# A change to a kernel

A Trainium2 kernel in raw Bass. Each change is traced through the code before it is run; then its result is given, and at the end why.

## The inputs

From the reference program:

~~~python
D_MODEL = 1024
BATCH = 1
SEQ = 256
DEPTH = 2
CHUNK = 64
HEAD_DIM = 64
N_HEADS_ATTN = 8
N_IDX_HEADS = 4
IDX_DIM = 64
TOPK_MAX = 256
Q_BLOCK = 64
N_HEADS_RET = 4
N_HEADS_MLSTM = 4
CONV_WIDTH = 4
ROPE_THETA = 10000.0
N_EXPERTS = 16
N_GROUPS = 4
EXPERTS_PER_GROUP = N_EXPERTS // N_GROUPS
TOP_K_EXPERTS = 2
D_FF_EXPERT = 256
LN_EPS = 1e-5
MIX_ATTN = N_HEADS_ATTN * HEAD_DIM
MIX_RET = N_HEADS_RET * HEAD_DIM
MIX_MLSTM = N_HEADS_MLSTM * HEAD_DIM
D_MIX = MIX_ATTN + MIX_RET + MIX_MLSTM
DEEPNORM_ALPHA = (2.0 * DEPTH) ** 0.25
DEEPNORM_BETA = (8.0 * DEPTH) ** -0.25
SPLIT_SIZES = (
    MIX_ATTN, MIX_ATTN, MIX_ATTN,
    N_IDX_HEADS * IDX_DIM, IDX_DIM, N_IDX_HEADS,
    MIX_RET, MIX_RET, MIX_RET, MIX_RET,
    MIX_MLSTM, MIX_MLSTM, MIX_MLSTM, MIX_MLSTM,
    N_HEADS_MLSTM, N_HEADS_MLSTM,
)
IN_PROJ_WIDTH = sum(SPLIT_SIZES)
SPLIT_OFFSETS = tuple(int(v) for v in np.cumsum((0,) + SPLIT_SIZES)[:-1])
SPLIT_POINTS = SPLIT_OFFSETS[1:]
BLOCK = 128
def setup_inputs(seed=0):
    out = dict(first_inputs(seed))
    for name, value in second_inputs(seed + 1).items():
        if name != "x":
            out[name + "_2"] = value
    return out
def setup_inputs(seed=0):
    import zlib
    import numpy as np
    out = dict(_drawn_inputs(seed))
    spreads = {}
    factors = {'i_bias': 64.0,
     'conv_b': 4.193,
     'lam_k1_2': 5.04,
     'lam_q2_2': 3.417,
     'lam_k2_2': 3.135,
     'gmlp_ln_b_2': 5.255,
     'swa_sinks_2': 4.212,
     'g_ple_gate_2': 4.403}
    for name, (base, spread) in spreads.items():
        noise = np.random.default_rng([zlib.crc32(name.encode()), seed]).standard_normal(out[name].shape)
        drawn = base * np.exp(spread * noise) if base else spread * noise
        out[name] = __import__('jax').numpy.asarray(drawn.astype(out[name].dtype))
    for name, factor in factors.items():
        out[name] = (out[name] * factor).astype(out[name].dtype)
    return out
~~~

## The kernel

This version passes the check below. Parts that the changes do not touch are left out, as marked.

~~~python
from contextlib import ExitStack
import concourse.bass as bass
from concourse import mybir
import numpy as np
F32 = mybir.dt.float32
F32R = mybir.dt.float32r
I32 = mybir.dt.int32
U32 = mybir.dt.uint32
ALU = mybir.AluOpType
ACT = mybir.ActivationFunctionType
AX = mybir.AxisListType
P = 128
D = 1024
SEQ = 256
TT = SEQ // P
KT = D // P
# ... lines 17 to 37 left out
NE = 16
NG = 4
EG = NE // NG
FE = 256
# ... lines 42 to 55 left out
DENSE = 2
BLOCKS = [(2, 3)] + [tuple(range(b * EG, b * EG + EG)) for b in range(1, NG + 1)]
NB = len(BLOCKS)
NU = BLOCKS[-1][-1] + 1
SLOTS = NB * P
def block_of(n):
    return n // EG
def next_features(n):
    return 1 if n == BLOCKS[0][0] else block_of(n) + 1 if 0 < block_of(n) < NB - 1 and n % EG == 1 else None
# ... lines 65 to 76 left out
EARLY_K = 1
# ... lines 78 to 92 left out
def ring_order():
    order = []
    for l, s in enumerate(FIRST):
        names = {0: "ada0 ada1 ada2 ada3 idx aq ada4 ak ada5 av ada6 mqk ada7 mvo rqk ada8 ada9 rvg wo0 wo1",
                 1: "idx aq ada4 ak ada5 av ada6 mqk ada7 mvo rqk ada8 ada9 rvg wo0 wo1"}[l].split()
        for n in range(NU):
            names.append(f"gu{n}")
# ... lines 100 to 102 left out
    for s in SECOND:
        order += [(s, n) for n in ["avcv", "aq", "ak", "buv", "cqk", "wo0", "wo1"]]
        order += [(s, f"gu{e}") for e in range(NF)] + [(s, "pg0"), (s, "pg1")]
# ... lines 106 to 111 left out
def first_down_order():
    return [(s, f"dn{n}") for s in FIRST for n in range(DENSE, NU)]
def transfers(stage, name):
    if name.startswith("gu") or name == "idx" or (stage[0] == "b" and name == "avcv"):
        return 2
    return 7 if stage[0] == "b" and name == "cqk" else 1
B_ADA, LN_MIX_G, LN_MIX_B, LN_FFN_G, LN_FFN_B = 0, 96, 112, 128, 144
G_MIX, G_FFN, G_PLE, B_SP, CONV_W, CONV_B = 160, 176, 192, 208, 216, 248
# ... lines 120 to 126 stand in the diff
C1 = {"decay": 0, "causal": NR * 384, "vis": NR * 384 + 256}
C1_W = NR * 384 + 256 + TT * SEQ
C2 = {"dist": 0, "wdist": TT * SEQ}
C2_W = 2 * TT * SEQ
def constants():
    p = np.arange(P)[:, None]
    j = np.arange(SEQ)[None, :]
    shared = np.zeros((P, C_SHARED), np.float32)
    shared[:, CONST["ident"]:CONST["ident"] + P] = np.eye(P)
    shared[:, CONST["invf"]:CONST["invf"] + HALF] = np.float32(10000.0) ** (
        -np.arange(HALF, dtype=np.float32) / np.float32(HALF))
    shared[:, CONST["first4"]:CONST["first4"] + NG] = np.arange(NG, 0, -1)
    shared[:, CONST["first16"]:CONST["first16"] + NE] = np.arange(NE, 0, -1)
    shared[:, CONST["before"]:CONST["before"] + P] = p < np.arange(P)[None, :]
# ... lines 141 to 146 stand in the diff
        decay = np.where(j >= p, np.exp(np.maximum(j - p, 0) * log_gamma), 0.0) * HD ** -0.5
        c1[:, h * 384:h * 384 + 256] = decay
        c1[:, h * 384 + 256:h * 384 + 384] = decay[:, :P]
    c1[:, C1["causal"]:C1["causal"] + SEQ] = np.where(j >= p, 0.0, -BIG)
    c2 = np.zeros((P, C2_W), np.float32)
    for t in range(TT):
        q = t * P + p
        c1[:, C1["vis"] + t * SEQ:C1["vis"] + (t + 1) * SEQ] = np.where(j < (q // 64 + 1) * 64, 0.0, -BIG)
        dist = np.abs(q - j)
        c2[:, t * SEQ:(t + 1) * SEQ] = dist
        c2[:, C2["wdist"] + t * SEQ:C2["wdist"] + (t + 1) * SEQ] = np.where(dist <= 128, dist, BIG)
    rows = np.zeros((NR, NR, P), np.float32)
    for h in range(NR):
        rows[h, h, :] = -1.0
    lam = np.array([[0.8 - 0.6 * np.exp(-0.3 * l), 0.2 + 0.6 * np.exp(-0.3 * l)] for l in range(DEPTH)], np.float32)
    return {"c_shared": shared, "c_first": c1, "c_second": c2, "c_rows": rows, "c_lam": lam}
class Done:
# ... lines 164 to 168 left out
    def step(self, name=None, stage=None):
        self.n += 1
        if name is not None:
            self.also(name, stage)
        return 1
# ... lines 174 to 177 left out
    def of(self, stage, name):
        return self.known[stage, name] if self.known else 1
    def at(self, by, name):
        return self.of(by.stage, name)
    def now(self):
        return self.n
class Ring:
    def __init__(self, sems, slots, order):
        self.sems, self.slots, self.order = sems, slots, order
        self.place = {key: c for c, key in enumerate(order)}
        self.count, total = {}, [0] * slots
        for c, (stage, name) in enumerate(order):
            total[c % slots] += 16 * transfers(stage, name)
            self.count[stage, name] = total[c % slots]
    def slot(self, stage, name):
        return self.place[stage, name] % self.slots
    def sem(self, stage, name):
        return self.sems[self.slot(stage, name)]
    def level(self, stage, name):
        return self.count[stage, name]
    def earlier(self, stage, name):
        c = self.place[stage, name] - self.slots
        return self.order[c] if c >= 0 else None
def program(nc, ins, out, known):
    ctx = ExitStack()
    with ctx:
# ... lines 204 to 212 left out
        slots_x = nc.dram_tensor("slots_x", (SLOTS, D), F32).ap()
        slots_y = nc.dram_tensor("slots_y", (SLOTS, D), F32).ap()
        slots_gate = nc.dram_tensor("slots_gate", (SLOTS, EG), F32).ap()
# ... lines 216 to 233 left out
        ex, ex_parts = sb_parts("ex", [P, 3, TT * FE])
        sact = ex[:, 0, :].rearrange("p (t f) -> p t f", t=TT)
        hid = ex[:, 1, :].rearrange("p (t f) -> p t f", t=TT)
        hidT = ex_parts[:, 2, :].rearrange("p (t f n) -> p t f n", t=TT, f=FE // P)
        prm = ex[:, 1, 0:2 * P].rearrange("p (a n) -> p a n", a=2)
        small = sb("small", [P, SMALL])
# ... lines 240 to 262 left out
        psum = ctx.enter_context(nc.psum_tensor("psum", [P, 8, N], F32))
        tensor_done, vector_done, scalar_done = sem("tensor_done"), sem("vector_done"), sem("scalar_done")
# ... lines 265 to 276 left out
        xg_landed, slot_gates_landed = sem("xg_landed"), sem("slot_gates_landed")
# ... lines 278 to 280 left out
        T = Done(tensor_done, known.get("T"))
        V = Done(vector_done, known.get("V"))
        A = Done(scalar_done, known.get("A"))
        S = Done(None, known.get("S"))
# ... lines 285 to 324 left out
        def take(name, reader, bank=None, pair=False):
            if bank is None:
                bank = turn[0] + (turn[0] % 2 if pair else 0)
                bank %= 6
                turn[0] = (bank + (2 if pair else 1)) % 6
            banks = (bank, bank + 1) if pair else (bank,)
            for done, stage, mark in dict.fromkeys(on_bank[b] for b in banks if b in on_bank):
                pe.wait_ge(done.sem, done.of(stage, mark))
            for b in banks:
                on_bank[b] = (reader, T.stage, ("read", name))
            bank_of[T.stage, name] = (bank, pair)
            return psum[:, bank:bank + 2, :] if pair else psum[:, bank, :]
        def bank(E, name):
            b, pair = bank_of[E.stage, name]
            return psum[:, b:b + 2, :] if pair else psum[:, b, :]
# ... lines 340 to 358 left out
        grow = ex.rearrange("p a n -> p (a n)").rearrange("p (r n) -> p r n", r=6)
# ... lines 360 to 374 left out
        own = ex[:, 1, 0:TT * P].rearrange("p (t n) -> p t n", t=TT)
        by_token = ex[:, 0, 0:SEQ]
        restart()
        w_hi = [buf(KT, N, of=arena_parts) for _ in range(2)]
        d_hi = [buf(FE // P, D, of=arena_parts) for _ in range(2)]
        hidT_lo = buf(TT, FE // P, P, of=arena_parts)
        assert used[0] <= tail, (used[0], tail)
        used[0] = free
        dense_hid = buf(DENSE, TT, FE)
        at_d = 2 * KT * N
        f_slots = [dring[:, i] for i in range(DS)] + [arena[:, at_d + i * FE // P * D:at_d + (i + 1) * FE // P * D].rearrange("p (f n) -> p f n", n=D) for i in range(FS - DS)]
        at_T = at_d + (FS - DS) * FE // P * D
# ... lines 387 to 392 stand in the diff
        y2m = arena[:, 2 * KT * N:2 * KT * N + TT * D].rearrange("p (t n) -> p t n", t=TT)
        used[0] = tail
        h_hi = (o_cat_parts[:, :, :].rearrange("p t (k n) -> p t k n", n=P),
                buf(TT, KT, P, of=arena_parts))
        h_hi3 = arena_parts[:, 2 * KT * N:2 * KT * N + TT * D].rearrange("p (t k n) -> p t k n", t=TT, n=P)
# ... lines 398 to 409 left out
        scores, biased, bmask, onehot, sel, gate = (sc(TT * NE) for _ in range(6))
        pairs, gsum, key4, t2 = sc(8 * 6), sc(8), sc(8), sc(TT)
        place, gate4, slot_gates, many, over_group = sc(8), sc(TT * EG), sc(NB * EG), sc(NG), sc(1)
# ... lines 413 to 418 left out
        c8 = ex[0:KT, 0, 0:P]
# ... lines 420 to 430 left out
        def transposed(tag, src, t, at, ready=None):
            lower, upper = take((tag, t, 0), V, at), take((tag, t, 1), A, at + 1)
            for k in (4, 5, 6, 7, 0, 1, 2, 3):
                if ready is not None and k % 4 == 0:
                    pe.wait_ge(vector_done, V.at(T, (*ready, k // 4)))
                last = nc.tensor.transpose((upper if k >= 4 else lower)[:, k % 4 * P:(k % 4 + 1) * P],
# ... lines 437 to 456 left out
        def token_product(ps, t, w, n, ks=range(KT)):
# ... lines 458 to 476 left out
        def transposed_parts(tag, src, t, at, before, mark):
            halves = [take((tag, t, h), V, at + h) for h in range(2)]
            pe.wait_ge(vector_done, V.of(before, mark))
# ... lines 480 to 483 left out
        def upper_product(ps, hi, t, name, w_of, rest, started=True):
# ... lines 485 to 525 left out
        def pe_experts(ne, stage):
            hi = h_hi[stage[0] == "b"]
            def gu(e, t, ks=range(KT)):
                if t:
                    pe.wait_ge(vector_done, V.at(T, ("hid", e - 1, 1)))
# ... lines 531 to 536 left out
                last.then_inc(tensor_done, T.step((f"gu{t}", e)))
            def tr(e, t):
                pe.wait_ge(vector_done, V.at(T, ("hid", e, t)))
# ... lines 540 to 565 left out
        def pe_first(l):
# ... lines 567 to 612 left out
            if l == 0:
                pe.wait_ge(vector_done, V.of("start", "cact"))
# ... lines 615 to 654 left out
                last.then_inc(tensor_done, T.step((name, "T", t)))
# ... lines 656 to 674 left out
            def gates_T():
                pe.wait_ge(vector_done, V.at(T, ("gates", 1)))
# ... lines 677 to 865 left out
            def router():
                ps = take("router", A, 4)
                for k in range(KT):
                    o = ps[:, 0:SEQ].rearrange("p (t n) -> p t n", t=TT)
                    nc.tensor.matmul(o, wr_hi_parts[:, k * NE:k * NE + P], h_hi[0][:, :, k, :], start=k == 0, stop=False)
                    nc.tensor.matmul(ps[:, 0:SEQ], wr_hi_parts[:, k * NE:k * NE + P], h_lo[:, k, :], start=False, stop=False)
                    last = nc.tensor.matmul(o, wr_parts[:, k * NE:k * NE + P], h_hi[0][:, :, k, :], start=False, stop=k == KT - 1)
# ... lines 873 to 890 left out
            for t in range(TT):
                last = nc.tensor.transpose(ps[:, t * NE:(t + 1) * NE], scoresT[:, t * P:(t + 1) * P], ident[0:NE, 0:NE])
            last.then_inc(tensor_done, T.step("scores"))
            first_half_gu(stage, 1, range(4)).then_inc(tensor_done, T.step(("gu", 0)))
            def ranks():
                pe.wait_ge(vector_done, V.at(T, "groups"))
                ps = take("ranks", V, 3)
                before = cshared[:, CONST["before"]:CONST["before"] + P]
                all_of = ones[:, 0:P]
                nc.tensor.matmul(ps[:, 0:NG], before, gsum[:, 0:NG], start=True, stop=True)
                nc.tensor.matmul(ps[:, NG:2 * NG], before, gsum[:, NG:2 * NG], start=True, stop=False)
                nc.tensor.matmul(ps[:, NG:2 * NG], all_of, gsum[:, 0:NG], start=False, stop=True)
                nc.tensor.matmul(ps[:, 2 * NG:3 * NG], all_of, gsum[:, 0:NG], start=True, stop=False)
                nc.tensor.matmul(ps[:, 2 * NG:3 * NG], all_of, gsum[:, NG:2 * NG], start=False, stop=True).then_inc(tensor_done, T.step("ranks"))
# ... lines 905 to 916 stand in the diff
                    if k % 4 == 0:
                        pe.wait_ge(vector_done, V.at(T, ("parts", n, k // 4)))
                    last = split_product(ps, h_hi[0][:, t, k, :], h_lo[:, k, t * P:(t + 1) * P],
                                         w[:, k, :], w_rest[:, k, 0:N], k == 0, k == KT - 1)
                return last
            def unit_gate_up(n):
                b = block_of(n)
                if n == BLOCKS[b][0]:
# ... lines 925 to 927 left out
                pe.wait_ge(vector_done, V.at(T, ("hid", n - 2) if n - 2 >= DENSE else ("up read", 1, n % 2)))
                pe.sem_inc(waited)
                gate_up(psum[:, n % 2, :], n, b % 2).then_inc(tensor_done, T.step(("gu", n)))
# ... lines 931 to 934 left out
            def unit_tr(n):
                pe.wait_ge(vector_done, V.at(T, ("hid", n)))
                hid_transposed(psum[:, 2 + n % 2, :], hid[:, n % 2, :], ("tr", n))
            def dense_tr(e, t):
                pe.wait_ge(vector_done, V.at(T, ("dense hid", e, t)))
                pe.sem_inc(waited)
                before = {(0, 0): ("hidT", NU - 3), (1, 0): ("hidT", NU - 2), (0, 1): ("hidT", NU - 1), (1, 1): ("dense hidT", 1, 0)}[e, t]
                pe.wait_ge(scalar_done, A.at(T, before))
                hid_transposed(psum[:, dense_bank(e, t), :], dense_hid[:, e, t, :], ("dense tr", e, t))
            def down(at, hT_of, w, first, final):
                for f in range(FE // P):
                    for h in range(2):
                        last = nc.tensor.matmul(psum[:, at + h, :], hT_of[:, f, :], w[:, f, h * N:(h + 1) * N],
                                                start=first and f == 0, stop=final and f == FE // P - 1)
                return last
            def unit_down(n):
# ... lines 951 to 955 left out
                down(at, plain_hidT[:, n % 2], f_slots[DF.slot(stage, f"dn{n}")], n == BLOCKS[b][0], n == BLOCKS[b][-1]).then_inc(tensor_done, T.step(("dn", n)))
                if n == BLOCKS[b][-1]:
                    on_bank[at], on_bank[at + 1] = (V, stage, ("out", b, 0)), (A, stage, ("out", b, 1))
            def dense_down(e, t):
# ... lines 960 to 966 left out
                pe.wait_ge(scalar_done, A.at(T, ("dense hidT", e, t)))
                down(4 + 2 * t, dense_hidT(e, t), dense_weights(stage)[:, e], e == 0, False).then_inc(tensor_done, T.step(("dense dn", e, t)))
            def joined(t):
                pe.wait_ge(y_gathered[t], 16 * (l + 1))
                for h in range(2):
                    last = nc.tensor.matmul(psum[:, 4 + 2 * t + h, :], ident, yg[:, t, h * N:(h + 1) * N], start=False, stop=True)
                last.then_inc(tensor_done, T.step(("joined", t)))
            ranks()
# ... lines 975 to 985 stand in the diff
                    slot_features(next_features(n))
                if n > DENSE:
                    unit_down(n - 1)
                unit_sum(n)
# ... lines 990 to 1004 left out
            T.also("dense")
            for t in range(TT):
                on_bank[t] = (V, stage, ("hid", NU - 2 + t))
                on_bank[3 - t] = (A, stage, ("dense hidT", t, 1))
# ... lines 1009 to 1093 left out
                last.then_inc(tensor_done, T.step((tag, "S", s)))
# ... lines 1095 to 1264 left out
        def ts(o, a, s1, s2, op0, op1=None):
            if op1 is None:
                return nc.vector.tensor_scalar(o, a, s1, None, op0)
            return nc.vector.tensor_scalar(o, a, s1, s2, op0, op1)
# ... lines 1269 to 1278 left out
        def ada(stage, name, s, before, early=None):
            first = 0 if early is None else EARLY_K
# ... lines 1281 to 1287 left out
            ts(a, w[:, first, 0:N], cact[:, first:first + 1], None, ALU.mult).then_inc(vector_done, V.step())
# ... lines 1289 to 1301 left out
        def sum_gate(c, ps, name, number):
            dve.wait_ge(tensor_done, T.at(V, ("sum", name)))
            dve.wait_ge(gate_bias_loaded, 16 * number)
# ... lines 1305 to 1327 left out
        def head_variance(name, hn, sq, hs, hv):
            vsum(hs, hn).then_inc(vector_done, V.step())
            dve.wait_ge(vector_done, V.now())
            ts(hs, hs, 1.0 / HD, None, ALU.mult).then_inc(vector_done, V.step())
# ... lines 1332 to 1338 left out
            ts(hv, hv, 1.0 / HD, LN_EPS, ALU.mult, ALU.add).then_inc(vector_done, V.step((name, "var")))
# ... lines 1340 to 1356 left out
        def moments(name, t):
# ... lines 1358 to 1361 left out
            ts(rstd[:, t:t + 1], agg[:, 2 * t + 1:2 * t + 2], LN_EPS, None, ALU.add).then_inc(vector_done, V.step((name, "var", t)))
            dve.wait_ge(vector_done, V.now())
        def normed(name, t):
# ... lines 1365 to 1367 left out
            for c in (1, 0):
                n = slice(c * N, (c + 1) * N)
                ts(x[:, t, n], x[:, t, n], agg[:, 2 * t:2 * t + 1], rstd[:, TT + t:TT + t + 1], ALU.subtract, ALU.mult).then_inc(vector_done, V.step(("xn", name, t, c)))
# ... lines 1371 to 1376 left out
        def modulated(tag, name, t, scale, shift=None):
            dve.wait_ge(tensor_done, T.at(V, (tag, t, 0)))
            ps = bank(V, (tag, t, 0))
            for k in range(4):
                o, a = hT[:, k, t * P:(t + 1) * P], ps[:, k * P:(k + 1) * P]
                if shift is None:
                    ts(o, a, scale[:, k:k + 1], None, ALU.mult).then_inc(vector_done, V.step((name, t, 0, k)))
                else:
                    ts(o, a, scale[:, k:k + 1], shift[:, k:k + 1], ALU.mult, ALU.add).then_inc(vector_done, V.step((name, t, 0, k)))
# ... lines 1386 to 1401 left out
        def chunk_rest(stage, name, q, n=N):
            k = slice(4 * q, 4 * q + 4)
            dve.wait_ge(scalar_done, A.of(stage, ("hi", name, q)))
            tt(g_rest(stage, name)[:, k, 0:n], gslot(stage, name)[:, k, 0:n], rounded(stage, name, q)[:, :, 0:n], ALU.subtract).then_inc(vector_done, V.step(("lo", name, q), stage))
        def weights_rest(e, qs=range(2)):
            w, w_rest, hi = gslot(V.stage, f"gu{e}"), g_rest(V.stage, f"gu{e}"), w_hi[e % 2]
            for q in qs:
                k = slice(q * KT // 2, (q + 1) * KT // 2)
                dve.wait_ge(scalar_done, A.at(V, ("w_hi", e, q)))
                tt(w_rest[:, k, 0:N], w[:, k, 0:N], hi[:, k, :], ALU.subtract).then_inc(vector_done, V.step(("parts", e, q)))
# ... lines 1412 to 1418 left out
        def dve_experts(ne, more):
            def scaled_hid(e, t):
                dve.wait_ge(scalar_done, A.at(V, ("silu", e, t)))
                stt(hid[:, t, :], psum[:, t, FE:2 * FE], scale[:, t:t + 1], sact[:, t, :], ALU.mult, ALU.mult).then_inc(vector_done, V.step(("hid", e, t)))
# ... lines 1423 to 1431 left out
        def parameter_columns():
# ... lines 1433 to 1436 left out
            for c in (8, 32):
                ts(bcol[:, :, c:c + 8], bcol[:, :, c:c + 8], 1.0, None, ALU.add).then_inc(vector_done, V.step())
            dve.wait_ge(vector_done, V.now())
        def rotation(t, cos):
# ... lines 1441 to 1449 left out
            if cos == 0:
                ts(ang, invf, posf[:, t:t + 1], None, ALU.mult).then_inc(vector_done, V.step())
                dve.wait_ge(vector_done, V.now())
            ts(k, ang, 1.0 / TWO_PI, 0.25 * cos, ALU.mult, ALU.add).then_inc(vector_done, V.step())
            dve.wait_ge(vector_done, V.now())
            ts(k, k, ROUND, None, ALU.add).then_inc(vector_done, V.step())
            dve.wait_ge(vector_done, V.now())
            ts(k, k, -ROUND, None, ALU.add).then_inc(vector_done, V.step())
# ... lines 1458 to 1463 left out
            ts(r, r, np.pi / 2 * cos, None, ALU.add).then_inc(vector_done, V.step())
            dve.wait_ge(vector_done, V.now())
            o = (cosf if cos else sinf)[:, t, HALF:HD]
            ts(o, r, -3.141592, 3.141592, ALU.max, ALU.min).then_inc(vector_done, V.step(("angle", t, cos)))
# ... lines 1468 to 1471 left out
        def rotation_tables(t):
            dve.wait_ge(scalar_done, A.at(V, ("trig", t)))
            nc.vector.tensor_copy(cosf[:, t, 0:HALF], cosf[:, t, HALF:HD]).then_inc(vector_done, V.step())
            ts(sinf[:, t, 0:HALF], sinf[:, t, HALF:HD], -1.0, None, ALU.mult).then_inc(vector_done, V.step())
            dve.wait_ge(vector_done, V.now())
        def dve_first(l):
# ... lines 1478 to 1500 left out
            else:
                scale, shift = folded["mix"]
                for t in range(TT):
                    dve.wait_ge(tensor_done, T.of(FIRST[l - 1], ("joined", t)))
# ... lines 1505 to 1513 left out
            slots = {}
            def rope_chunk(name, t, nh):
# ... lines 1516 to 1519 left out
                if i >= 3:
                    dve.wait_ge(tensor_done, T.at(V, (slots[i - 3][0], "T", slots[i - 3][1])))
                o = roped[:, i % 3, :]
                if name == "idx":
                    nc.vector.tensor_copy(iw[:, t * (NI + 2 * NR):(t + 1) * (NI + 2 * NR)], ps[:, IW - IQ:N_IDX]).then_inc(vector_done, V.step(("gates", t)))
# ... lines 1525 to 1530 left out
            def top_k(t):
# ... lines 1532 to 1545 left out
                ts(bias[:, t, 0:nk], w, -2.0e38, -BIG, ALU.is_gt, ALU.mult).then_inc(vector_done, V.step())
                dve.wait_ge(vector_done, V.now())
            def scale_iw(t):
                ts(iw_of[t], iw_of[t], (NI * HD) ** -0.5, None, ALU.mult).then_inc(vector_done, V.step())
# ... lines 1550 to 1583 left out
            def gate_rows():
                dve.wait_ge(tensor_done, T.at(V, "gatesT"))
                ps = bank(V, "gatesT")
                ts(g4[:, 0, :], ps[0:NR, 0:SEQ], ibias[0:NR, l:l + 1], None, ALU.add).then_inc(vector_done, V.step())
                dve.wait_ge(vector_done, V.now())
                ts(g4[:, 1, :], ps[0:NR, SEQ:2 * SEQ], fbias[0:NR, l:l + 1], None, ALU.add).then_inc(vector_done, V.step(("read", "gatesT")))
# ... lines 1590 to 1592 left out
                ts(g4[:, 1, :], g4[:, 1, :], 0.0, None, ALU.min).then_inc(vector_done, V.step())
                dve.wait_ge(vector_done, V.now())
            def conv(b):
# ... lines 1596 to 1599 left out
                ts(o, cin[:, b, 0:SEQ], taps[0], pcol[:, CONV_B + 4 * l + b:CONV_B + 4 * l + b + 1], ALU.mult, ALU.add).then_inc(vector_done, V.step())
# ... lines 1601 to 1727 left out
            weights_rest(0)
            scale, shift = folded["ffn"]
            if l == 0:
                dve.wait_ge(slots_filled, 16 * (NB + 1))
# ... lines 1732 to 1745 left out
            weights_rest(1)
            dve.wait_ge(tensor_done, T.at(V, "scores"))
            scores = bank(V, "scores")[:, 0:TT * NE]
            v3 = lambda a, n: a.rearrange("p (t n) -> p t n", n=n)
            tt(v3(biased, NE), v3(scores, NE), br[:, :].unsqueeze(1).to_broadcast([P, TT, NE]), ALU.add).then_inc(vector_done, V.step())
            dve.wait_ge(vector_done, V.now())
            b4, pr = v3(biased, EG), v3(pairs, 6)
# ... lines 1753 to 1762 left out
            def first_best(o, src, key, n, weights):
                vmax(t2, v3(src, n)).then_inc(vector_done, V.step())
                dve.wait_ge(vector_done, V.now())
                tt(v3(key, n), v3(src, n), over(t2, TT, n), ALU.is_equal).then_inc(vector_done, V.step())
# ... lines 1767 to 1769 left out
                vmax(t2, v3(key, n)).then_inc(vector_done, V.step())
                dve.wait_ge(vector_done, V.now())
                tt(v3(o, n), v3(key, n), over(t2, TT, n), ALU.is_equal).then_inc(vector_done, V.step())
                dve.wait_ge(vector_done, V.now())
            first4 = cshared[:, CONST["first4"]:CONST["first4"] + NG]
            first16 = cshared[:, CONST["first16"]:CONST["first16"] + NE]
            first_best(gsum, gsum, key4, NG, first4)
            V.also("groups")
# ... lines 1778 to 1784 stand in the diff
                    V.also(("dense hid", e, t))
            dense_up(0, 0)
            shared = lambda name, n: cshared[:, CONST[name]:CONST[name] + n]
            each_tile = lambda a: a.unsqueeze(1).to_broadcast([P, TT, NG])
            dve.wait_ge(tensor_done, T.at(V, "ranks"))
            ranks = bank(V, "ranks")
            stt(v3(place, NG), v3(ranks[:, 0:2 * NG], NG), float(P), each_tile(shared("past", NG)), ALU.is_ge, ALU.mult).then_inc(vector_done, V.step())
            dve.wait_ge(vector_done, V.now())
            tt(place, place, ranks[:, 0:2 * NG], ALU.add).then_inc(vector_done, V.step())
            dve.wait_ge(vector_done, V.now())
            tt(v3(place, NG), v3(place, NG), each_tile(shared("base", NG)), ALU.add).then_inc(vector_done, V.step())
            dve.wait_ge(vector_done, V.now())
            tt(place, place, gsum, ALU.mult).then_inc(vector_done, V.step())
# ... lines 1798 to 1803 stand in the diff
            dve.wait_ge(vector_done, V.now())
# ... lines 1805 to 1810 stand in the diff
            dve.wait_ge(vector_done, V.now())
            first_best(sel, bmask, onehot, NE, first16)
            stt(bmask, sel, -BIG, bmask, ALU.mult, ALU.add).then_inc(vector_done, V.step())
            dve.wait_ge(vector_done, V.now())
            first_best(biased, bmask, onehot, NE, first16)
            tt(sel, sel, biased, ALU.add).then_inc(vector_done, V.step())
            dve.wait_ge(vector_done, V.now())
            tt(gate, sel, scores, ALU.mult).then_inc(vector_done, V.step(("read", "scores")))
            dve.wait_ge(vector_done, V.now())
            vsum(t2, v3(gate, NE)).then_inc(vector_done, V.step())
            dve.wait_ge(vector_done, V.now())
            nc.vector.reciprocal(t2, t2).then_inc(vector_done, V.step())
            dve.wait_ge(vector_done, V.now())
            tt(v3(gate, NE), v3(gate, NE), over(t2, TT, NE), ALU.mult).then_inc(vector_done, V.step())
            dve.wait_ge(vector_done, V.now())
            by_member = gate.rearrange("p (t g j) -> p t j g", t=TT, g=NG)
# ... lines 1827 to 1841 stand in the diff
                    return
                kind, c = DURING[l][n - 2]
                name = during(l, n - 2)
                ps = psum[:, 2 + (n - 1) % 2, :]
                if c in GATES:
# ... lines 1847 to 1851 left out
            def unit_hid(n):
                dve.wait_ge(scalar_done, A.at(V, ("silu", n)))
                stt(hid[:, n % 2, :], psum[:, n % 2, FE:2 * FE], slot_gates[:, n:n + 1], sact[:, n % 2, :], ALU.mult, ALU.mult).then_inc(vector_done, V.step(("hid", n)))
            def block_out(b):
                if b or l:
                    dve.wait_ge(y_written, 16 * (NB * l + b))
# ... lines 1858 to 1866 stand in the diff
                if b and n == BLOCKS[b][0]:
                    block_out(b - 1)
                if n + 2 < NU:
                    weights_rest(n + 2, range(1, 2))
                if next_features(n) is not None:
                    slot_features(next_features(n))
                if n == DENSE:
# ... lines 1874 to 1877 left out
                if n == DENSE + 2:
# ... lines 1879 to 1883 left out
            block_out(NB - 1)
# ... lines 1885 to 1887 left out
        def scale_of(name, t):
            dve.wait_ge(scalar_done, A.at(V, (("scale", name), "ss", t)))
            ts(scale_var[:, t:t + 1], scale_ss[:, t:t + 1], 1.0 / D, RMS_EPS, ALU.mult, ALU.add).then_inc(vector_done, V.step((("scale", name), "var", t)))
# ... lines 1891 to 1894 left out
        def rms_var(name, t):
# ... lines 1896 to 1899 left out
            ts(rstd[:, t:t + 1], total, 1.0 / D, RMS_EPS, ALU.mult, ALU.add).then_inc(vector_done, V.step((name, "var", t)))
# ... lines 1901 to 1919 left out
        def dve_second(l):
# ... lines 1921 to 1923 left out
            def joined(t, h):
                if h == 0:
                    dve.wait_ge(tensor_done, T.of(FIRST[-1], ("joined", t)))
# ... lines 1927 to 1958 left out
            for t in range(TT):
                ts(own[:, t, :], ones[:, 0:P], scale[:, t:t + 1], None, ALU.mult).then_inc(vector_done, V.step("own" if t else None))
# ... lines 1961 to 1968 left out
            ts(subrow, subrow, lamc[:, 1:2], None, ALU.mult).then_inc(vector_done, V.step())
# ... lines 1970 to 1976 left out
            def gate_moments():
                for t in range(TT):
# ... lines 1979 to 1984 left out
                    ts(rstd[:, t:t + 1], agg[:, 2 * t + 1:2 * t + 2], RMS_EPS, None, ALU.add).then_inc(vector_done, V.step(("vn", "var") if t else None))
                    dve.wait_ge(vector_done, V.now())
            def gate_norm(t):
# ... lines 1988 to 1991 left out
                ts(vn[:, t, :], buv[:, t, GW:2 * GW], agg[:, 2 * t:2 * t + 1], rstd[:, TT + t:TT + t + 1], ALU.subtract, ALU.mult).then_inc(vector_done, V.step())
# ... lines 1993 to 1997 left out
            ts(nsinks, sinks, -1.0, None, ALU.mult).then_inc(vector_done, V.step())
# ... lines 1999 to 2021 left out
                dve.wait_ge(tensor_done, T.at(V, (tag, "S", s)))
# ... lines 2023 to 2043 left out
            def diff_read(t):
# ... lines 2045 to 2049 left out
                ts(second, second, lam, None, ALU.mult).then_inc(vector_done, V.step())
# ... lines 2051 to 2056 left out
            def diff_var(t):
# ... lines 2058 to 2064 left out
                ts(hv2[:, heads], hv2[:, heads], 1.0 / HD, RMS_EPS, ALU.mult, ALU.add).then_inc(vector_done, V.step(("diff", "var", t)))
# ... lines 2066 to 2196 left out
        def _(dve):
# ... lines 2198 to 2201 left out
            nc.vector.memset(wr[:, KT * NE:], 0.0).then_inc(vector_done, V.step("wr_pad"))
# ... lines 2203 to 2214 left out
        def rounded_weights(e, qs=range(2)):
            act.wait_ge(G.sem(A.stage, f"gu{e}"), G.level(A.stage, f"gu{e}"))
# ... lines 2217 to 2220 left out
        def rounded_half(stage, name, q, n=N):
            act.wait_ge(G.sem(stage, name), G.level(stage, name))
            before, done, mark = rounded_before(stage, name, q)
            act.wait_ge(done.sem, done.of(before, mark))
# ... lines 2225 to 2255 left out
        def act_experts(ne, more, scaled, between):
            def silu(e, t):
                act.wait_ge(tensor_done, T.at(A, (f"gu{t}", e)))
# ... lines 2259 to 2276 left out
        def act_first(l):
# ... lines 2278 to 2295 left out
                act.wait_ge(tensor_done, T.at(A, (name, "T", t)))
# ... lines 2297 to 2366 left out
            for s in range(len(ATT)):
# ... lines 2368 to 2376 left out
                if s == 3:
                    if l == 0:
                        act.wait_ge(tables_loaded, 16 * TABLES)
                        act.wait_ge(vector_done, V.of("start", "wr_pad"))
# ... lines 2381 to 2417 left out
            activate(scoresT, bank(A, "router")[0:NE, 0:SEQ], ACT.Sigmoid).then_inc(scalar_done, A.step("router"))
            A.also(("read", "router"))
            def dense_silu(e, t, done):
                act.wait_ge(tensor_done, T.at(A, done))
                activate(sact[:, t, :], psum[:, t, 0:FE], ACT.Silu).then_inc(scalar_done, A.step(("dense silu", e, t)))
            def unit_silu(n):
                act.wait_ge(tensor_done, T.at(A, ("gu", n)))
# ... lines 2425 to 2433 left out
            def slot_features(b):
                modulated_T(f"xg{b}", f"hg{b}", b % 2, *folded["ffn"], hi=h_hi[0])
            def block_out(b):
                if b or l:
                    act.wait_ge(y_written, 16 * (NB * l + b))
                act.wait_ge(tensor_done, T.at(A, ("dn", BLOCKS[b][-1])))
# ... lines 2440 to 2485 left out
        def act_second(l):
# ... lines 2487 to 2534 left out
            def quarter(name, n):
# ... lines 2536 to 2538 left out
                act.wait_ge(done.sem, done.of(before, mark))
# ... lines 2540 to 2708 left out
        def free_slot(stage, name):
            if G.earlier(stage, name) is not None:
                before, used = G.earlier(stage, name)
                done, mark = last_use(before, used)
                sp.wait_ge(done.sem, done.of(before, mark))
# ... lines 2714 to 2730 left out
        def load_down(stage, name, src):
# ... lines 2732 to 2734 left out
            elif DN.earlier(stage, name) is not None:
                before, used = DN.earlier(stage, name)
                sp.wait_ge(tensor_done, T.of(before, ("dn1", int(used[2:]))))
                sp.sem_inc(waited)
            load(dslot(stage, name), src, DN.sem(stage, name))
        def load_first_down(stage, n, src):
# ... lines 2741 to 2743 left out
            if DF.earlier(stage, f"dn{n}") is not None:
                before, used = DF.earlier(stage, f"dn{n}")
                sp.wait_ge(tensor_done, T.of(before, ("dn", int(used[2:]))))
                sp.sem_inc(waited)
            load(f_slots[DF.slot(stage, f"dn{n}")], src, DF.sem(stage, f"dn{n}"))
# ... lines 2749 to 2753 left out
        def sp_first(l):
# ... lines 2755 to 2767 left out
            for name in names[:names.index("gu0")]:
# ... lines 2769 to 2785 left out
                if name == "ak":
                    if l:
# ... lines 2788 to 2790 left out
                        sp.wait_ge(y_written, 16 * NB * l)
# ... lines 2792 to 2829 left out
            load(dense_weights(stage), ins["w_down"][l:l + 1, 0:DENSE].rearrange("a e (f p) n -> p (a e) f n", p=P), G.sem(stage, "dd"))
            if l == DEPTH - 1:
                load_first(SECOND[0])
        def sp_second(l):
# ... lines 2834 to 2844 left out
            if l == 0:
                sp.wait_ge(tensor_done, T.of(FIRST[-1], (f"xg{NB - 1}", (NB - 1) % 2, 0)))
                load(cblock[:, 0:C2_W], ins["c_second"], const_loaded)
                sp.wait_ge(tensor_done, T.of(FIRST[-1], "dense"))
            else:
                sp.wait_ge(tensor_done, T.of(SECOND[l - 1], ("pg", 1, 1)))
# ... lines 2851 to 2863 left out
            else:
                sp.wait_ge(vector_done, V.of(SECOND[l - 1], ("x", "ple", 1)))
# ... lines 2866 to 2873 left out
            for e in range(NF):
                load_halves(stage, f"gu{e}", by_row(wf[:, e * FE:(e + 1) * FE]), by_row(wf[:, DFF + e * FE:DFF + (e + 1) * FE]))
# ... lines 2876 to 2885 left out
        def pool_first(l):
            stage = FIRST[l]
            Q.begin(stage)
            if l == 0:
# ... lines 2890 to 2892 left out
                for b in range(NB):
                    nc.gpsimd.dma_start(slots_x[b * P:(b + 1) * P, :], x[:, b % TT, :]).then_inc(slots_filled, 16)
                with nc.allow_non_contiguous_dma("four gates a slot"):
                    nc.gpsimd.dma_start(slots_gate.rearrange("(b p) j -> p b j", p=P), x[:, 0, 0:NB * EG].rearrange("p (b j) -> p b j", j=EG)).then_inc(slots_filled, 16)
                pool.wait_ge(slots_filled, 16 * (NB + 1))
            pool.wait_ge(vector_done, V.at(Q, "dest"))
# ... lines 2899 to 2912 stand in the diff
            for t in range(TT):
                nc.gpsimd.indirect_dma_start(yg[:, t, :], None, slots_y, bass.IndirectOffsetOnAxis(ap=dest[:, t:t + 1], axis=0)).then_inc(y_gathered[t], 16)
        @block.gpsimd
        def _(pool):
            Q.begin("start")
# ... lines 2918 to 2920 left out
        def _(sp):
# ... lines 2922 to 2928 left out
            sp.wait_ge(vector_done, V.of(SECOND[-1], ("x", "ple", 0)))
            sp.dma_start(token_major(out)[:, 0, :], x[:, 0, :]).then_inc(stored, 16)
            for c in range(2):
                n = slice(c * N, (c + 1) * N)
                sp.wait_ge(vector_done, V.of(SECOND[-1], ("x", "ple", 1, c)))
# ... lines 2934 to 2941 left out
def kernel(**inputs):
    import concourse.bacc as _bacc
    from concourse.bass_utils import run_bass_kernel_spmd as _run
    arrays = {f"in_{n}": np.ascontiguousarray(inputs[n]) for n in _INS}
# ... lines 2946 to 2956 left out
~~~

## The check

Each version is built for the chip and then run in the instruction-level simulator with its race detector on. The run must end, and the outputs must be finite and agree with the reference within bounds. A version can fail by a data race, a semaphore race, a deadlock, NaN or inf, wrong values, a read of memory that it has not written, or a refusal by the build. The simulator fills memory that was never written with NaN and refuses most reads of bytes that still belong to an earlier tile. The race detector takes semaphore waits and drains, with what follows from them, as order. Queue order serves between TensorE's matmuls and transposes, except in the row-tile case below; on another engine it does not order a compute instruction's write after an earlier compute instruction's read, whatever the distance. It also counts as data races, when nothing orders them, two engines on one PSUM bank and 32-partition quadrant, reads included; two matmuls from different row tiles of one tiling mode into one bank and quadrant; and two Pool instructions in which different Q7 cores both read or both write the same 16 partitions, the cores being counted from each operand's start partition. A wait on an engine's compute instruction covers its earlier compute instructions. Most reads of SBUF or PSUM bytes last written under another tensor's name are refused, padding included.

## Change 1, to the kernel above

~~~diff
--- before.py
+++ after.py
@@ -120,7 +120,7 @@
 CONST = {}
 _at = 0
 for _name, _w in (("ident", P), ("invf", HALF), ("first4", NG), ("first16", NE), ("before", P), ("base", NG),
-                  ("past", NG), ("number", NG), ("shared", 0)):
+                  ("past", NG), ("number", NG), ("column", P), ("shared", 0)):
     CONST[_name] = _at
     _at += _w
 C_SHARED = _at
@@ -141,6 +141,7 @@
     shared[:, CONST["base"]:CONST["base"] + NG] = P * np.arange(NG)
     shared[:, CONST["past"]:CONST["past"] + NG] = (NG - 1) * P - P * np.arange(NG)
     shared[:, CONST["number"]:CONST["number"] + NG] = np.arange(NG)
+    shared[:, CONST["column"]:CONST["column"] + P] = np.arange(P)
     c1 = np.zeros((P, C1_W), np.float32)
     for h in range(NR):
         log_gamma = np.log1p(-(2.0 ** (-5.0 - h)))
@@ -387,6 +388,7 @@
         first_hidT = [arena[:, at_T + i * FE:at_T + (i + 1) * FE].rearrange("p (f n) -> p f n", n=P) for i in range(2)]
         yg = arena[:, 2 * KT * N:2 * KT * N + TT * D].rearrange("p (t n) -> p t n", t=TT)
         xg, yout = cblock[:, 0:D], cblock[:, 1152:1152 + D]
+        first_slots = ex[:, 1, 0:TT * P].rearrange("p (t n) -> p t n", t=TT)
         plain_hidT = ex[:, 2, :].rearrange("p (t f n) -> p t f n", t=TT, f=FE // P)
         used[0] = tail
         y2, pTT = buf(TT, D), buf(PLE // P, SEQ)
@@ -905,12 +907,27 @@
             def slot_features(b):
                 t, at = b % 2, 6 - 2 * (b % 2)
                 lower, upper = take((f"xg{b}", t, 0), V, at), take((f"xg{b}", t, 1), A, at + 1)
-                pe.wait_ge(xg_landed, 16 * (NB * l + b + 1))
+                pe.wait_ge(xg_landed, 16 * ((NB - 1) * l + b))
                 pe.sem_inc(waited)
                 for k in (4, 5, 6, 7, 0, 1, 2, 3):
                     last = nc.tensor.transpose((upper if k >= 4 else lower)[:, k % 4 * P:(k % 4 + 1) * P], xg[:, k * P:(k + 1) * P], ident)
                     if k % 4 == 3:
                         last.then_inc(tensor_done, T.step((f"xg{b}", t, k // 4)))
+            def first_features():
+                lower, upper = take(("xg0", 0, 0), V, 6), take(("xg0", 0, 1), A, 7)
+                pe.wait_ge(vector_done, V.at(T, "first slots"))
+                for k in (4, 5, 6, 7, 0, 1, 2, 3):
+                    for t in range(TT):
+                        last = nc.tensor.matmul((upper if k >= 4 else lower)[:, k % 4 * P:(k % 4 + 1) * P], x[:, t, k * P:(k + 1) * P], first_slots[:, t, :],
+                                                start=t == 0, stop=t == TT - 1)
+                    if k % 4 == 3:
+                        last.then_inc(tensor_done, T.step(("xg0", 0, k // 4)))
+            def first_gates():
+                pe.wait_ge(vector_done, V.at(T, "gates of slots"))
+                ps = take("slot gates", V, 5)
+                for t in range(TT):
+                    last = nc.tensor.matmul(ps[:, 0:EG], first_slots[:, t, :], gate4[:, t * EG:(t + 1) * EG], start=t == 0, stop=t == TT - 1)
+                last.then_inc(tensor_done, T.step("slot gates"))
             def gate_up(ps, n, t, ks=range(KT)):
                 w, w_rest = w_hi[n % 2], g_rest(stage, f"gu{n}")
                 for k in ks:
@@ -975,11 +992,11 @@
             pe.wait_ge(vector_done, V.at(T, ("up read", 0, 0)))
             pe.sem_inc(waited)
             gate_up(psum[:, 0, :], 1, 0).then_inc(tensor_done, T.step(("gu0", 1)))
+            first_features()
             pe.wait_ge(vector_done, V.at(T, ("up read", 0, 1)))
             pe.sem_inc(waited)
-            gate_up(psum[:, 1, :], 1, 1, range(6))
-            slot_features(0)
-            gate_up(psum[:, 1, :], 1, 1, range(6, KT)).then_inc(tensor_done, T.step(("gu", 1)))
+            gate_up(psum[:, 1, :], 1, 1).then_inc(tensor_done, T.step(("gu", 1)))
+            first_gates()
             for n in range(DENSE, NU - 1):
                 unit_gate_up(n)
                 if next_features(n) is not None:
@@ -1778,7 +1795,7 @@
             def dense_up(e, t):
                 dve.wait_ge(scalar_done, A.at(V, ("dense silu", e, t)))
                 o, up = dense_hid[:, e, t, :], psum[:, t, FE:2 * FE]
-                if (e, t) == (0, 0):
+                if e == 0:
                     tt(o, up, sact[:, t, :], ALU.mult).then_inc(vector_done, V.step(("up read", e, t)))
                 else:
                     stt(o, up, gate[:, t * NE + e:t * NE + e + 1], sact[:, t, :], ALU.mult, ALU.mult).then_inc(vector_done, V.step(("up read", e, t)))
@@ -1798,6 +1815,8 @@
             dve.wait_ge(vector_done, V.now())
             vsum(t2, v3(place, NG)).then_inc(vector_done, V.step())
             dve.wait_ge(vector_done, V.now())
+            for t in range(TT):
+                ts(first_slots[:, t, :], shared("column", P), t2[:, t:t + 1], None, ALU.is_equal).then_inc(vector_done, V.step("first slots" if t else None))
             nc.vector.tensor_copy(dest[:, :], t2).then_inc(vector_done, V.step("dest"))
             dve.wait_ge(vector_done, V.now())
             stt(many, ranks[:, 2 * NG:3 * NG], float(P), shared("number", NG), ALU.is_gt, ALU.mult).then_inc(vector_done, V.step(("read", "ranks")))
@@ -1805,6 +1824,7 @@
             vsum(over_group, many).then_inc(vector_done, V.step())
             dve.wait_ge(vector_done, V.now())
             nc.vector.tensor_copy(og_tile[:, :], over_group).then_inc(vector_done, V.step("og"))
+            dense_up(0, 1)
             ts(key4, gsum, -1.0, BIG, ALU.add, ALU.mult).then_inc(vector_done, V.step())
             dve.wait_ge(vector_done, V.now())
             tt(v3(bmask, EG), b4, over(key4, 8, EG), ALU.add).then_inc(vector_done, V.step())
@@ -1827,15 +1847,17 @@
             slot4 = v3(gate4, EG)
             vsum(slot4[:, :, 0:DENSE], by_member[:, :, 0:DENSE, 1:NG]).then_inc(vector_done, V.step())
             vsum(slot4[:, :, DENSE:EG], by_member[:, :, DENSE:EG, :]).then_inc(vector_done, V.step("gates of slots"))
-            ts(dense_hid[:, 0, 0, :], dense_hid[:, 0, 0, :], gate[:, 0:1], None, ALU.mult).then_inc(vector_done, V.step(("dense hid", 0, 0)))
-            dense_up(0, 1)
-            weights_rest(2)
+            for t in range(TT):
+                ts(dense_hid[:, 0, t, :], dense_hid[:, 0, t, :], gate[:, t * NE:t * NE + 1], None, ALU.mult).then_inc(vector_done, V.step(("dense hid", 0, t)))
             dense_up(1, 0)
             def slot_features(b):
                 modulated(f"xg{b}", f"hg{b}", b % 2, scale, shift)
                 features_rest(f"hg{b}", b % 2, h_hi[0])
             slot_features(0)
+            weights_rest(2)
             dense_up(1, 1)
+            dve.wait_ge(tensor_done, T.at(V, "slot gates"))
+            nc.vector.tensor_copy(slot_gates[:, 0:EG], bank(V, "slot gates")[:, 0:EG]).then_inc(vector_done, V.step(("read", "slot gates")))
             weights_rest(3)
             def read_sum(n):
                 if n - 2 not in DURING[l]:
@@ -1858,9 +1880,10 @@
                 dve.wait_ge(tensor_done, T.at(V, ("dn", BLOCKS[b][-1])))
                 dve.sem_inc(waited)
                 nc.vector.tensor_copy(yout[:, 0:N], psum[:, 6 - 2 * (b % 2), :]).then_inc(vector_done, V.step(("out", b, 0)))
-            dve.wait_ge(slot_gates_landed, 16 * (l + 1))
             for n in range(DENSE, NU):
                 b = block_of(n)
+                if n == BLOCKS[1][0]:
+                    dve.wait_ge(slot_gates_landed, 16 * (l + 1))
                 unit_hid(n)
                 if n + 2 < NU:
                     weights_rest(n + 2, range(1))
@@ -2899,14 +2922,14 @@
             for t in range(TT):
                 nc.gpsimd.indirect_dma_start(slots_x, bass.IndirectOffsetOnAxis(ap=dest[:, t:t + 1], axis=0), x[:, t, :], None).then_inc(x_scattered, 16)
             pool.wait_ge(x_scattered, 16 * TT * (l + 1))
-            nc.gpsimd.dma_start(xg, slots_x[0:P, :]).then_inc(xg_landed, 16)
+            nc.gpsimd.dma_start(xg, slots_x[P:2 * P, :]).then_inc(xg_landed, 16)
             pool.wait_ge(vector_done, V.at(Q, "gates of slots"))
             for t in range(TT):
                 nc.gpsimd.indirect_dma_start(slots_gate, bass.IndirectOffsetOnAxis(ap=dest[:, t:t + 1], axis=0), gate4[:, t * EG:(t + 1) * EG], None).then_inc(gates_scattered, 16)
             pool.wait_ge(gates_scattered, 16 * TT * (l + 1))
             with nc.allow_non_contiguous_dma("four gates a slot"):
-                nc.gpsimd.dma_start(slot_gates.rearrange("p (b j) -> p b j", j=EG), slots_gate.rearrange("(b p) j -> p b j", p=P)).then_inc(slot_gates_landed, 16)
-            for b in range(1, NB):
+                nc.gpsimd.dma_start(slot_gates[:, EG:].rearrange("p (b j) -> p b j", j=EG), slots_gate[P:, :].rearrange("(b p) j -> p b j", p=P)).then_inc(slot_gates_landed, 16)
+            for b in range(2, NB):
                 pool.wait_ge(tensor_done, T.at(Q, (f"xg{b - 1}", (b - 1) % 2, 0)))
                 nc.gpsimd.dma_start(xg, slots_x[b * P:(b + 1) * P, :]).then_inc(xg_landed, 16)
             pool.wait_ge(y_written, 16 * NB * (l + 1))
~~~

### Trace

1. Hunks in order.
 - `CONST` gains `column` (128 words); `constants()` fills it with 0..127.
 - `first_slots` is a view of `ex[:, 1, 0:256]`.
 - PE: `slot_features` counts `(NB - 1) * l + b`. `first_features` writes banks 6 and 7; `first_gates` writes bank 5, columns 0:4. The call order around expert 1 changes.
 - DVE: `dense_up` leaves out the gate for both tiles of e=0, two `is_equal` ops write `first_slots`, `dense_up(0, 1)` and `weights_rest(2)` move, and a copy fills `slot_gates[:, 0:EG]`. The wait on `slot_gates_landed` moves to n=4.
 - Pool: `xg` starts at block 1, the gate DMA covers `slots_gate[P:]`, and the loop starts at b=2.

2. Constants. Offsets accumulate, and `column` sits before the zero-width `shared`, so the earlier names keep their places and `C_SHARED` grows by 128. Growth is 512 bytes per partition.

3. Is the one-hot the right gather? `dest` copies `t2`, and `first_slots[token, t, c]` is 1 where `t2 == c`. For group g with rank r below 128, dest is 128g + r; for r at least 128 it is r + (3 - g)·128 + 128g = r + 384, hence at least 512. Only group 0 with r < 128 falls in 0..127, which is block 0. The product with stationary `x[:, t, k*P:(k+1)*P]` and moving `first_slots[:, t, :]` is [feature, slot], the layout the transpose gave. Both contraction tiles are summed by `start=t == 0, stop=t == TT - 1`. Empty slots become 0 with gate 0, and no token gathers them. Values close.

4. PSUM flags. In bank 7, k=4 opens columns 0:128, closes with t=1, then k=5 opens 128:256. The Trainium skill's PSUM page says `first_mm` clears bits over the bank, not data; groups here follow one another, so none is broken. Steps are named `("xg0", 0, 1)` then `("xg0", 0, 0)`, the same names the readers wait on.

5. Does `first_slots` collide with `hid[:, 0, :]`, the same 256 words? `unit_hid(2)` is the next writer shown. It waits for `("silu", 2)`, which waits for `("gu", 2)`; on PE that follows `first_features()` and `first_gates()`. Reads come before the overwrite. Before the `is_equal`, DVE has waited on `ranks` and on `("dense silu", 0, 0)`, covering earlier PE and ACT users. PE reads after `V.at(T, "first slots")`, marked on t=1 and covering t=0. `t2` is settled by the wait after `vsum(t2, ...)`.

6. Operand `x`. The Pool scatter reads it after `dest` on the same vector semaphore; `first slots` sits just before `dest`, with no write to `x` between. Ordered equally.

7. Does the new PE order deadlock? PE waits for `("up read", 0, 0)`, then `first slots`, which DVE reaches after `ranks`. Next PE waits for `("up read", 0, 1)`; DVE now issues that after `og`, needing only ACT's silu of expert 0. `gates of slots` follows on DVE without a later PE result. `dense_up(1, 1)` needs `("gu", 1)`, issued before `first_gates`. The copy needs `slot gates`, whose latest DVE need is `gates of slots`. `slot_features(0)` no longer precedes the end of expert 1, but its inputs come from `first_features`, already issued. ACT's exact order is left out; none of the shown waits forms a cycle.

8. `dense_up` for e=0 writes an ungated product; later `ts(dense_hid[:, 0, t, :], ..., gate[:, t * NE:t * NE + 1], ...)` applies expert 0's gate for t=0 and t=1 and marks `("dense hid", 0, t)`. The `also` stands in the other branch, so no mark is early. A wait follows `dense_up(0, 1)` after `key4`, so the in-place read is ordered.

9. Overwriting h for t=0: `features_rest` touches columns PE read in `gate_up(psum[:, 0, :], 1, 0)`. That product precedes `first_features` on PE, and DVE waits for `xg0`. Closed.

10. Bank 5: `take("slot gates", V, 5)` waits for the old reader. `slot_features(1)` at n=2 takes banks 4 and 5, so it waits for `("read", "slot gates")`, which the DVE copy steps. No two engines meet there.

11. Semaphore counts. Four `xg` DMAs per layer: l=0 waits 16, 32, 48, 64; l=1 waits 80 to 128. The b=2 DMA waits for `("xg1", 1, 0)`, the last half read. `slot_gates_landed` gets 16 per layer, and n=4 = `BLOCKS[1][0]` waits 16·(l+1) before the first column from the DMA. Shapes: 16 columns beside 512 rows as 4 blocks of 128, matching.

12. Riskiest place: `slot_gates[:, 0:EG]` written by DVE, then `slot_gates[:, 2:3]` read as a pointer scalar in `unit_hid(2)`. Which line orders it? After the copy come `weights_rest(3)`, two subtractions over 4·512 elements with waits on ACT only, then the wait for `("silu", 2)`. That chain needs `("gu", 2)`, whose shown vector waits (`("up read", 1, 0)`, `("parts", 2, ...)`) precede the copy. No semaphore shown covers the copy; lines 925 to 927 and ACT's loop are left out. The Trainium skill's Vector engine page says one intervening DVE op removes the stale read; here there are two long ones. The check's stated distance-blind refusal is for a write after a read, and this is a read after a write. For n=3 the `("parts", 3, ...)` wait on PE covers it.

13. Later reuse: the layer 1 copy into `slot_gates` comes after many vector waits past layer 0's reads, so the write after read is ordered.

14. Weighing: values, counts, banks and slot reuse close. The one exposed place is step 12, a same-engine read two long instructions behind its writer. A race there is the first failure if the detector asks for a wait; the separation makes a pass somewhat likelier. The forecast is a narrow pass.

Verdict before the run: it passes the check (chance of passing: 58 in 100).

### Result

The version failed with a data race.

~~~text
RaceCondition: Single-core race (core 0)
READ(small) without proper synchronization with prior op WRITE(small) which is DVE instruction #409, but this READ is only synchronized with DVE instructions through #407.
Prior Instruction I-8101 : DVE TensorCopy wait:S[tensor_done]>=110 out=[dt.float32@small_set+512:[[736, 128], [1, 4]]] in=[dt.float32@psum_set+2560:[[4096, 128], [1, 4]]]  update:S[vector_done]++1
Current Instruction I-8107 : DVE TensorScalarPtr wait:S[scalar_done]>=110 out=[dt.float32@ex_set+512:[[1536, 128], [1, 256]]] in=[dt.float32@psum_set+256:[[4096, 128], [1, 256]], dt.float32@small_set+514:[[736, 128], [1, 1]], dt.float32@ex_set:[[1536, 128], [1, 256]]] op0=AluOpType.mult reverse0=False op1=AluOpType.mult reverse1=False apply_transpose=False is_tensor_scalar_addr=False is_scalar_tensor_tensor=True is_tensor_tensor_scan=False negate_second_output=False  update:S[vector_done]++1
~~~

## Trying a fix

Step 12 named this exposure. DVE #409 is the copy into `slot_gates[:, 0:EG]` (element 512 of `small`, four wide); the read at 514 is the pointer scalar `slot_gates[:, 2:3]` of `unit_hid(2)`, covered only through #407. Distance did not serve; a vector wait must.

~~~diff
--- before.py
+++ after.py
@@ -1859,4 +1859,5 @@
             dve.wait_ge(tensor_done, T.at(V, "slot gates"))
             nc.vector.tensor_copy(slot_gates[:, 0:EG], bank(V, "slot gates")[:, 0:EG]).then_inc(vector_done, V.step(("read", "slot gates")))
+            dve.wait_ge(vector_done, V.now())
             weights_rest(3)
             def read_sum(n):
~~~

The wait counts the copy itself, so the scalar reads of units 2 and 3 follow it in both layers. It needs only earlier DVE work, so it adds no cycle, and it steps no counter. The remaining risk is a later fault that the race hid: the reordered block loads, layer 1's counts, or values. The traced counts and reuse close, so a pass is likely. Chance of passing: 85 in 100.

The patched version passed the check.

The run confirms that the added wait ends the race and that outputs agree over both layers; the patched version was not run on a chip. It cures the fault: the wait counts the copy itself. It also holds `weights_rest(3)` back until the copy has completed, which the race does not require: any wait that covers the copy and stands before the read in `unit_hid(2)` would serve. The change is otherwise whole.

## Why change 1 failed

The rule that decides is the check's: semaphore waits and drains give order, and between compute instructions of one engine queue order alone serves only TensorE's matmuls and transposes, except in the row-tile case. The message applies it to a DVE read after a DVE write.

Before the change, the wait on `slot_gates_landed` ahead of the loop covered the DMA that wrote every column.

On a chip, the Trainium skill's Vector engine page says one intervening DVE op removes the stale read, so likely only the checker objects; not run.

The trace in hindsight. Step 12 wrote "No semaphore shown covers the copy". Step 14 then let the pass win. It leaned on the Vector engine page's intervening op, which describes silicon, and on reading the check's sentence about a write after an earlier read as if a read after a write were exempt.

The printed code orders such reads with a wait: after `vsum(over_group, many)` stands `dve.wait_ge(vector_done, V.now())` before `over_group` is read, and the same line stands between many other dependent DVE pairs. The patched version gives the new copy that line.

The message's count through #407 could likely be derived too: `("parts", 2, 1)`, `dense_up(1, 1)`, then the copy at #409.

Step 7 has one false clause, that "`slot_features(0)` no longer precedes the end of expert 1": on DVE it still stands before `dense_up(1, 1)`, and on PE `first_features()` comes before all of `gate_up(psum[:, 1, :], 1, 1)`. The step's conclusion does not depend on it. Steps 3, 5, 10 and 11 hold.

To carry over. When a change replaces a DMA-written operand with one written by the reading engine itself, and moves the old landing wait away, look for a semaphore wait or a drain that covers the new write, directly or through another engine. Intervening DVE ops may spare the chip but do not satisfy this race detector.
